# A change to a kernel

A Trainium2 kernel in raw Bass. Each change is traced through the code before it is run; then its result is given, and at the end why.

## The inputs

From the reference program:

~~~python
D_MODEL = 2048
BATCH = 1
SEQ = 256
DEPTH = 2
N_EVEN = (DEPTH + 1) // 2
N_ODD = DEPTH // 2
RMS_EPS = 1e-6
HG_HEADS = 8
HG_KDIM = 128
HG_VDIM = D_MODEL // 2 // HG_HEADS
HG_CHUNK = 64
HG_K_TOTAL = HG_HEADS * HG_KDIM
HG_V_TOTAL = HG_HEADS * HG_VDIM
SB_HEADS = 8
SB_HEAD_DIM = D_MODEL // 2 // SB_HEADS
SB_BLOCK = 128
SB_TOTAL = SB_HEADS * SB_HEAD_DIM
AB_SIZES = (HG_K_TOTAL, HG_K_TOTAL, HG_V_TOTAL, HG_V_TOTAL, SB_TOTAL, SB_TOTAL, SB_TOTAL)
AB_IN_DIM = sum(AB_SIZES)
AB_SPLITS = tuple(int(v) for v in np.cumsum(AB_SIZES)[:-1])
MIX_WIDTH = HG_V_TOTAL + SB_TOTAL
POOL_WINDOWS = (2, 4, 8, 16)
N_POOL_GROUPS = len(POOL_WINDOWS)
POOL_GROUP = D_MODEL // N_POOL_GROUPS
FFN_HIDDEN = -(-8 * D_MODEL // (3 * 256)) * 256
kernel_name = 'hgrn2_stickbreak_pool_hybrid'
_drawn_inputs = setup_inputs
def setup_inputs(seed: int = 0) -> dict:
    key = jax.random.key(seed)
    ks = jax.random.split(key, 14)
    f32 = jnp.float32
    nrm = lambda k, shape, fan_in: jax.random.normal(k, shape, f32) * (fan_in ** -0.5)
    return {
        'x': jax.random.normal(ks[0], (BATCH, SEQ, D_MODEL), f32),
        'mix_norm': 1.0 + 0.02 * jax.random.normal(ks[1], (DEPTH, D_MODEL), f32),
        'ffn_norm': 1.0 + 0.02 * jax.random.normal(ks[2], (DEPTH, D_MODEL), f32),
        'final_norm': 1.0 + 0.02 * jax.random.normal(ks[3], (D_MODEL,), f32),
        'ab_w_in': nrm(ks[4], (N_EVEN, D_MODEL, AB_IN_DIM), D_MODEL),
        'lb_logits': 0.1 * jax.random.normal(ks[5], (N_EVEN + 1, HG_K_TOTAL), f32),
        'hg_out_norm': 1.0 + 0.02 * jax.random.normal(ks[6], (N_EVEN, HG_VDIM), f32),
        'ab_w_out': nrm(ks[7], (N_EVEN, MIX_WIDTH, D_MODEL), MIX_WIDTH),
        'pool_w': nrm(ks[8], (N_ODD, N_POOL_GROUPS, POOL_GROUP, POOL_GROUP), POOL_GROUP),
        'pool_scale': 1.0 + 0.02 * jax.random.normal(ks[9], (N_ODD, D_MODEL), f32),
        'ffn_w_gate': nrm(ks[10], (DEPTH, D_MODEL, FFN_HIDDEN), D_MODEL),
        'ffn_w_up': nrm(ks[11], (DEPTH, D_MODEL, FFN_HIDDEN), D_MODEL),
        'ffn_w_down': nrm(ks[12], (DEPTH, FFN_HIDDEN, D_MODEL), FFN_HIDDEN),
    }
def setup_inputs(seed=0):
    import zlib
    import numpy as np
    out = dict(_drawn_inputs(seed))
    spreads = {}
    factors = {'mix_norm': 2.741,
     'ffn_norm': 3.272,
     'final_norm': 2.939,
     'lb_logits': 8.0,
     'hg_out_norm': 6.301,
     'pool_scale': 4.78}
    for name, (base, spread) in spreads.items():
        noise = np.random.default_rng([zlib.crc32(name.encode()), seed]).standard_normal(out[name].shape)
        drawn = base * np.exp(spread * noise) if base else spread * noise
        out[name] = __import__('jax').numpy.asarray(drawn.astype(out[name].dtype))
    for name, factor in factors.items():
        out[name] = (out[name] * factor).astype(out[name].dtype)
    return out
~~~

## The kernel

This version passes the check below. Parts that the changes do not touch are left out, as marked.

~~~python
from contextlib import ExitStack, contextmanager
from dataclasses import dataclass
import concourse.bass as bass
from concourse import mybir
F32 = mybir.dt.float32
F32R = mybir.dt.float32r
U32 = mybir.dt.uint32
ALU = mybir.AluOpType
ACT = mybir.ActivationFunctionType
AX = mybir.AxisListType
P = 128
TOKENS = 256
D = 2048
DT = D // P
FFN = 5632
HEADS = 8
PAIRS = HEADS // 2
EPS = 1e-6
RING = 4
AHEAD = 3
COLS = 256
DEPTH = 8
SLOT = DEPTH * COLS
QA, FA, IA, GA, QB, KB, VB = (1024 * n for n in range(7))
UNITS = (3, 2, 2, 2, 2)
WIDE = 512
WINDOWS = (2, 4, 8, 16)
GROUPS = len(WINDOWS)
SPILL = 16
HG_LINKS = 30
LEVELS = 7
S_V, J_V = (0, 12), (0, 5)
S_QK, J_QK = (4, 8, 16, 20), (1, 3, 6, 8)
HG_SLOTS, HG_JOBS = 8, 4
S_HG, J_HG = 24, 10
X_HG = 2 * PAIRS
S_OUTB, J_OUTB = S_HG + HG_SLOTS * PAIRS, J_HG + HG_JOBS * PAIRS
S_OUTA, J_OUTA = S_OUTB + 8, J_OUTB + 4
UNIT_ALL = sum(UNITS)
BLOCK, BLOCK_SUMS = 6, 4
FFN_SLOTS = 12 * UNIT_ALL + 6 * len(UNITS)
FFN_JOBS = 6 + 5 * len(UNITS)
S_FFN0, J_FFN0 = S_OUTA + 8, J_OUTA + 4
S_POOL, J_POOL = S_FFN0 + FFN_SLOTS, J_FFN0 + FFN_JOBS
S_FFN1, J_FFN1 = S_POOL + GROUPS, J_POOL + GROUPS
SLOTS, JOBS = S_FFN1 + FFN_SLOTS, J_FFN1 + FFN_JOBS
T_OUT, T_H0 = 0, 4
T_POOL = T_H0 + UNIT_ALL
T_MIX = T_POOL + 4
T_H1 = T_MIX + 4
T_HIDDEN = (T_H0, T_H1)
N_MIX0, N_FFN0, N_MIX1, N_FFN1, N_FINAL = range(5)
V_MIX, V_FFN, V_LB, V_HGN, V_ALL = 0, 32, 64, 80, 81
@dataclass
class Group:
    layer: int
    a: int
    pair: int
    blocks: tuple = ()
    x: int = 0
    ups: tuple = ()
    j_up: int = 0
    slot: int = 0
    job: int = 0
    early: tuple = ()
    down: tuple = ()
    j_down: int = 0
    @property
    def first(self):
        return self.a == 1
    @property
    def homes(self):
        return (1, 0) if self.first else (0, 1)
    @property
    def final(self):
        return self.a + 2 == UNIT_ALL
PAIR_DOWN = ((0, 0), (1, 0), (0, 1), (1, 1), (2, 0), (2, 1), (3, 0), (3, 1))
AFTER = {4: 0, 5: 1, 6: 2}
def ffn_groups(s, j, layer):
    out, u = [], 0
    for index, n in enumerate(UNITS):
        g = Group(layer, u + n - 2, len(UNITS) * layer + index)
        if g.first:
            g.slot, g.job = s, j
            s, j = s + 8, j + 2
        g.blocks, g.x = (s, s + BLOCK + 4), s + 2 * BLOCK + 4
        g.ups, g.j_up = (s + BLOCK, g.x + 2), j
        s, j = g.x + 6, j + 1
        if g.first:
            g.early = tuple((s + m, j + m) for m in range(4))
            s, j = s + 4, j + 4
        g.down, g.j_down = tuple((s + k, m, i) for k, (m, i) in enumerate(PAIR_DOWN)), j
        s, j, u = s + 8, j + 4, u + n
        out.append(g)
    return out
LAYERS = (ffn_groups(S_FFN0, J_FFN0, 0), ffn_groups(S_FFN1, J_FFN1, 1))
assert LAYERS[0][-1].down[-1][0] + 1 == S_POOL and LAYERS[1][-1].down[-1][0] + 1 == SLOTS
assert LAYERS[0][-1].j_down + 4 == J_POOL and LAYERS[1][-1].j_down + 4 == JOBS
BLOCK_OF = {k + i: (k, i) for groups in LAYERS for g in groups for k in g.blocks for i in range(BLOCK)}
@dataclass
class Place:
    at: int
    free: int
    lap: int
def places():
    free = [(s % RING, s + 1) for s in range(S_FFN0 - RING, S_FFN0)]
    laps, out, s = [S_FFN0 // RING] * RING, {}, S_FFN0
    def take():
        at, lo = free.pop(0)
        laps[at] += 1
        return Place(at, lo, laps[at])
    while s < SLOTS:
        if s in BLOCK_OF:
            out[s] = b11, b12, b22, b21 = [take() for _ in range(4)]
            free += [(b22.at, s + 3), (b11.at, s + 4), (b12.at, s + 5), (b21.at, s + 6)]
            s += BLOCK
        else:
            out[s] = [take()]
            free.append((out[s][0].at, s + 1))
            s += 1
    return out
PLACES = places()
SOURCE = (0, 0, 2, 0, 1, 3)
def split_at(t):
    return t % RING if t < S_FFN0 else (t - S_FFN0) % AHEAD
def split_free(t):
    return t + 1 - (AHEAD if t >= S_FFN0 + AHEAD else RING)
assert S_FFN0 % RING == 0
SUM_FOR = {1: 1, 3: 3, 4: 2, 5: 4}
def block_index(s0):
    return [k for groups in LAYERS for g in groups for k in g.blocks].index(s0)
STORES = ((0, 3 * WIDE, D), (2 * WIDE, 3 * WIDE, D))
class Count:
    def __init__(self, base, stride=0, i=0):
        self.base, self.stride, self.i = base, stride, i
    def __add__(self, k):
        return Count(self.base + k, self.stride, self.i)
    def times(self, k):
        return Count(self.base * k, self.stride * k, self.i)
    def lap(self):
        return Count(self.base // RING, self.stride // RING, self.i)
    @property
    def place(self):
        assert self.stride % RING == 0
        return self.base % RING
    @property
    def parity(self):
        assert self.stride % 2 == 0
        return self.base % 2
    @property
    def value(self):
        return self.base + self.i * self.stride if self.stride else self.base
def need(eng, semaphore, count):
    v = count.value if isinstance(count, Count) else count
    if not (isinstance(v, int) and v <= 0):
        eng.wait_ge(semaphore, v)
class Chain:
    def __init__(self, eng, sem):
        self.eng, self.sem, self.base, self.n, self.used = eng, sem, 0, 0, 0
    def link(self, ins):
        ins.then_inc(self.sem, 1)
        self.n += 1
    def settle(self):
        self.eng.wait_ge(self.sem, self.base + self.n)
    @contextmanager
    def loop(self, first, end, per):
        start = self.base + self.n
        with self.eng.Fori(first, end) as i:
            self.base, self.n = i * per + (start - first * per), 0
            yield i
            assert self.n == per, f"{self.n} links in a loop's body"
        self.base, self.n = start + (end - first) * per, 0
def one(tile):
    v = tile.value if isinstance(tile, Count) else tile
    return slice(v, v + 1) if isinstance(v, int) else bass.ds(v, 1)
def both(tile):
    v = tile.value
    return slice(v, v + 2) if isinstance(v, int) else bass.ds(v, 2)
def tiles_of(p):
    return both(p.times(2))
def trunk(nc, x, mix_norm, ffn_norm, final_norm, ab_w_in, lb_logits, hg_out_norm, ab_w_out,
          pool_w, pool_scale, w_gate, w_up, w_down, out):
    with ExitStack() as ctx:
        def sb(name, shape, dt=F32):
            return ctx.enter_context(nc.sbuf_tensor(name, shape, dt))
        def sem(name):
            return ctx.enter_context(nc.semaphore(name))
        def semaphores(name, n):
            return [sem(f"{name}{i}") for i in range(n)]
        raw = sb("raw", [P, RING, SLOT])
        hi = sb("hi", [P, RING, SLOT], F32R)
        lo = sb("lo", [P, RING, SLOT], F32R)
        xn = sb("xn", [P, 2, D])
        act = sb("act", [P, DT, 2, TOKENS], F32R)
        mid = sb("mid", [P, DT, 2, TOKENS], F32R)
        ident = sb("ident", [P, P])
# ... lines 197 to 213 left out
        def pair(a):
            return work[:, a:a + 512].rearrange("p (c t) -> p c t", c=2)
# ... lines 216 to 236 left out
        def sums_view(a):
            return a.rearrange("p (u d h t) -> p u d h t", u=2, d=4, h=2)
# ... lines 239 to 241 left out
        def kept_view(a):
            return work[:, a:a + 1024].rearrange("p (d h t) -> p d h t", d=4, h=2)
# ... lines 244 to 251 left out
        main = ctx.enter_context(nc.psum_tensor("main", [P, 4, 512], F32))
        aux = ctx.enter_context(nc.psum_tensor("aux", [P, 4, 512], F32))
        def start_bank(n):
            return (main if n < 4 else aux)[:, n % 4, :].rearrange("p (c t) -> p c t", c=2)
        def bank(job):
            return main[:, 2 * job.parity:2 * job.parity + 2, :]
# ... lines 258 to 286 left out
        lo_ready = sem("lo_ready")
# ... lines 288 to 328 left out
        sum_made = sem("sum_made")
# ... lines 330 to 347 left out
        def _(sp):
            x_rows = x[0].rearrange("(h p) d -> p h d", p=P)
            def load_x(c):
                sp.dma_start(xn[:, :, WIDE * c:WIDE * (c + 1)], x_rows[:, :, WIDE * c:WIDE * (c + 1)]
                             ).then_inc(x_loaded[c], 16)
            def load(s, src, depth):
                need(sp, lo_ready, s + (1 - RING))
                size = depth * src.shape[-1]
                dst = raw[:, s.place, 0:size].rearrange("p (k c) -> p k c", k=depth)
                sp.dma_start(dst, src).then_inc(raw_loaded[s.place], 16)
            def block_rows(w, row, depth, col):
                return w[row:row + depth * P, bass.ds(col, COLS)].rearrange("(k p) c -> p k c", p=P)
            def wide_rows(w, row, col, depth=4):
                return w[row:row + depth * P, col:col + WIDE].rearrange("(k p) c -> p k c", p=P)
            def first_half(a):
                return raw[:, 0, 1024 * a:1024 * (a + 1)].rearrange("p (k c) -> p k c", k=2)
# ... lines 364 to 391 left out
            def place(p, src):
                sp.wait_ge(lo_ready, p.free)
                sp.dma_start(raw[:, p.at, :].rearrange("p (k c) -> p k c", k=4), src).then_inc(raw_loaded[p.at], 16)
            def gate_block(layer, g, k):
                for p, (row, u) in zip(PLACES[g.blocks[k]], ((0, 0), (0, 1), (1, 1), (1, 0))):
                    place(p, wide_rows(w_gate[layer], WIDE * (2 * k + row), WIDE * (g.a + u)))
            def unit(w, s, u):
                for k in range(4):
                    place(PLACES[s + k][0], wide_rows(w, WIDE * k, WIDE * u))
# ... lines 401 to 489 left out
        def _(sc):
            def copy(out_, in_):
                return nc.scalar.copy(out_, in_)
            def split(s):
                need(sc, raw_loaded[s.place], (s.lap() + 1).times(16))
                need(sc, slot_used, s + (1 - RING))
                copy(hi[:, s.place, :], raw[:, s.place, :]).then_inc(hi_ready, 1)
            def prepare(t):
                if t in BLOCK_OF:
                    s0, i = BLOCK_OF[t]
                    p = PLACES[s0][SOURCE[i]]
                    if i in SUM_FOR:
                        sc.wait_ge(sum_made, BLOCK_SUMS * block_index(s0) + SUM_FOR[i])
                    else:
                        sc.wait_ge(raw_loaded[p.at], 16 * p.lap)
                else:
                    p = PLACES[t][0]
                    sc.wait_ge(raw_loaded[p.at], 16 * p.lap)
                sc.wait_ge(slot_used, split_free(t))
                copy(hi[:, split_at(t), :], raw[:, p.at, :]).then_inc(hi_ready, 1)
            def take_cross(s, job):
                need(sc, slot_used, s + 1)
                need(sc, job_emptied, job)
                copy(cross, bank(job)[:, :, TOKENS:]).then_inc(cross_ready, 1)
            def sigmoid(out_, in_, scale=1.0):
                return nc.scalar.activation(out_, in_, ACT.Sigmoid, scale=scale)
            def root(out_, in_, scale):
                return nc.scalar.activation(out_, in_, ACT.Sqrt, bias=eps[:, 0:1], scale=scale)
# ... lines 518 to 524 left out
            def h_hi_of(c):
                sc.wait_ge(x_T, c + 1)
                for d in range(4):
                    nc.scalar.mul(act[:, 4 * c + d, 0, :], start_bank(2 * c + d // 2)[:, d % 2, :],
                                  vecs[:, V_MIX + 4 * c + d:V_MIX + 4 * c + d + 1]).then_inc(h_hi, 1)
# ... lines 530 to 592 left out
                if j == 1:
                    need(sc, divided, p.times(3) + (PAIRS + 1))
                    sigmoid(k, k).then_inc(f_sig, 1)
                if j == 3:
                    need(sc, divided, p.times(3) + (PAIRS + 2))
                    sigmoid(q, xl[1]).then_inc(q_sig, 1)
                if j == 7:
                    need(sc, divided, p.times(3) + (PAIRS + 3))
                    sigmoid(vT, gate).then_inc(g_sig, 1)
            def hg_last(p, j):
                if j == 0:
                    need(sc, level_done, p.times(LEVELS + 1) + (LEVELS + 1))
                    copy(att_cross, aux[:, 2, 0:2 * P].rearrange("p (h t) -> p h t", h=2)).then_inc(cross_att, 1)
                if j == 1:
                    need(sc, hg_pv, p + 1)
                    nc.scalar.activation(xl[0], aux[:, 0, :].rearrange("p (h t) -> p h t", h=2),
                                         ACT.Square).then_inc(hg_sq, 1)
                if j == 2:
                    need(sc, hg_mean, p + 1)
                    root(suf, aux[:, 3, :].rearrange("p (h t) -> p h t", h=2), 1.0 / P).then_inc(hg_rms, 1)
                if j == 3:
                    need(sc, hg_o, p + 1)
                    copy(mid[:, tiles_of(p), 0, :], xl[0]).then_inc(hg_hi, 1)
            for j in range(HG_SLOTS):
                hg_own(Count(0), j)
                sb_after(S_HG + j)
            with sc.Fori(1, PAIRS) as i:
                for j in range(HG_SLOTS):
                    hg_own(Count(0, 1, i), j)
                    hg_last(Count(-1, 1, i), j)
            def take_hi(k, dst, gain, o=None):
                sc.wait_ge(turned, k + 1)
                if gain is None:
                    o = aux[:, 2:4, :] if o is None else o
                    copy(dst, o.rearrange("p b (d t) -> p (b d) t", t=TOKENS)).then_inc(turn_hi, 1)
                    return
                for d in range(4):
                    ins = nc.scalar.mul(dst[:, d, :], aux[:, 2 + d // 2, (d % 2) * TOKENS:(d % 2 + 1) * TOKENS],
                                        vecs[:, gain + d:gain + d + 1])
                ins.then_inc(turn_hi, 1)
            def take_hidden(layer, u, u_local, o=None):
                take_hi(T_HIDDEN[layer] + u, mid[:, 4 * u_local:4 * u_local + 4, 0, :], None, o)
            def take_x(k, m, gain):
                take_hi(k, act[:, 4 * m:4 * m + 4, 0, :], gain + 4 * m)
            def square(norm, m):
                for h in range(2):
                    need(sc, sq_done, 8 * (norm - 1) + 2 * m + h)
                    nc.scalar.activation(squares, xn[:, h, WIDE * m:WIDE * (m + 1)], ACT.Square,
                                         accum_out=ssq[:, h, m:m + 1]).then_inc(sq_done, 1)
            def row_root(norm):
                sc.wait_ge(row_sum, norm)
                root(norms[:, norm, :], norms[:, norm, :], 1.0 / D).then_inc(row_rms, 1)
            def keep_x(k, m, gain, layer):
                sc.wait_ge(turned, k + 1)
                kept = x_kept[layer][m // 2][m % 2]
                for d in range(4):
                    ins = nc.scalar.mul(kept[:, d].rearrange("p h t -> p (h t)"),
                                        aux[:, 2 + d // 2, (d % 2) * TOKENS:(d % 2 + 1) * TOKENS],
                                        vecs[:, gain + 4 * m + d:gain + 4 * m + d + 1])
                ins.then_inc(x_copied, 1)
                sc.wait_ge(x_copied, 4 * layer + m + 1)
                copy(act[:, 4 * m:4 * m + 4, 0, :], kept.rearrange("p d h t -> p d (h t)")).then_inc(turn_hi, 1)
            def sums_hi(layer, k):
                sc.wait_ge(a_sums, 2 * layer + k + 1)
                for u in range(2):
                    ins = copy(sums[k][0][:, u].rearrange("p d h t -> p (d h t)"),
                               x_kept[layer][k][u].rearrange("p d h t -> p (d h t)"))
                ins.then_inc(a_hi, 1)
            for j in range(8):
                split(Count(S_OUTB + j + RING))
                hg_last(Count(PAIRS - 1), j)
            for j in range(8):
                if j < RING:
                    split(Count(S_OUTA + j + RING))
                elif j < RING + AHEAD:
                    prepare(S_OUTA + j + RING)
                if j % 2:
                    sc.wait_ge(job_emptied, J_OUTA + j // 2 + 1)
                    square(N_FFN0, j // 2)
                elif j > 0:
                    keep_x(T_OUT + j // 2 - 1, j // 2 - 1, V_FFN, 0)
            def squash(out_, in_, norm, h, used):
                need(sc, sig_used, used)
                sigmoid(out_, in_, norms[:, norm, h:h + 1]).then_inc(gate_sig, 1)
            def unit_out(s, bank_, norm, used):
                sc.wait_ge(slot_used, s + 1)
                for h in range(2):
                    squash(sig[:, h, :], bank_[:, h, :], norm, h, used)
            def keep_up(s, g, norm):
                sc.wait_ge(slot_used, s + 1)
                sc.wait_ge(turned, T_HIDDEN[g.layer] + g.a)
                for h in range(2):
                    ins = nc.scalar.mul(g_of[:, 0, h, :], bank_b[:, h, :], norms[:, norm, h:h + 1])
                ins.then_inc(up_kept, 1)
            def start_of_layer(layer, b):
                if layer == 0:
                    if b == 0:
                        row_root(N_FFN0)
                        keep_x(T_OUT + 3, 3, V_FFN, 0)
                else:
                    if b == 0:
                        keep_x(T_MIX + 2, 2, V_FFN + DT, 1)
                        sc.wait_ge(x_mixed, GROUPS)
                        square(N_FFN1, GROUPS - 1)
                    if b == 1:
                        keep_x(T_MIX + 3, 3, V_FFN + DT, 1)
                        row_root(N_FFN1)
                if b == 2:
                    sums_hi(layer, 0)
                if b == 4:
                    sums_hi(layer, 1)
            for layer, groups in enumerate(LAYERS):
                norm = (N_FFN0, N_FFN1)[layer]
                if layer == 1:
                    for g in range(GROUPS):
                        if g == 0:
                            row_root(N_MIX1)
                        prepare(S_POOL + g + AHEAD)
                        sc.wait_ge(job_emptied, J_POOL + g + 1)
                        copy(z_halves[g % 2][:, 0], zt[g % 2]).then_inc(z_hi, 1)
                        if g == 0:
                            take_x(T_POOL + 3, 3, V_MIX + DT)
                        else:
                            if g > 1:
                                keep_x(T_MIX + g - 2, g - 2, V_FFN + DT, 1)
                            sc.wait_ge(x_mixed, g)
                            square(N_FFN1, g - 1)
                def squash_gates(g, b):
                    used = 3 * g.pair
                    if b == 0:
                        sc.wait_ge(gate_ready, 4 * g.pair + 1)
                        squash(sig[:, 0, :], c11, norm, 0, used)
                    if b == 1:
                        sc.wait_ge(gate_ready, 4 * g.pair + 2)
                        squash(sig[:, 0, :], sig[:, 1, :], norm, 1, used + 1)
                    if b == 2:
                        for h in range(2):
                            sc.wait_ge(gate_ready, 4 * g.pair + 3 + h)
                            squash(sig[:, h, :], g_of[:, 1, h, :], norm, h, used + 2)
                for g in groups:
                    if g.first:
                        for b in range(8):
                            s = g.slot + b
                            if b == 3:
                                sc.wait_ge(row_rstd, 2 * layer + 2)
                                sc.wait_ge(a_ready, 2 * layer + 1)
                                unit_out(s, bank_a, norm, 3 * g.pair)
                            prepare(s + AHEAD)
                            start_of_layer(layer, b)
                    for i in range(BLOCK):
                        prepare(g.blocks[0] + i + AHEAD)
                        if g.first and i == 2:
                            take_hidden(layer, g.a - 1, 0, bank_b)
                    for b in range(4):
                        s = g.ups[0] + b
                        if b == 3:
                            keep_up(s, g, norm)
                        prepare(s + AHEAD)
                    for i in range(BLOCK):
                        s = g.blocks[1] + i
                        if i == 0:
                            sc.wait_ge(slot_used, s + 1)
                            copy(c11, bank_x).then_inc(p1_kept, 1)
                        prepare(s + AHEAD)
                    for i in range(2):
                        prepare(g.x + i + AHEAD)
                    for b in range(4):
                        squash_gates(g, b)
                        prepare(g.ups[1] + b + AHEAD)
                        if b == 2:
                            take_hidden(layer, g.a, g.homes[0])
                    for s, _ in g.early:
                        prepare(s + AHEAD)
                    for n, (s, m, i) in enumerate(g.down):
                        if s + AHEAD < SLOTS:
                            prepare(s + AHEAD)
                        if n == 0:
                            take_hidden(layer, g.a + 1, g.homes[1])
                        if g.final and layer == 0 and n in AFTER:
                            take_x(T_POOL + AFTER[n], AFTER[n], V_MIX + DT)
                        if g.final and layer == 0 and n == 6:
                            sc.wait_ge(windows_made, 2 * GROUPS)
                            copy(window_hi, window).then_inc(window_split, 1)
                        if g.final and i == 1 and not (layer == 1 and m == 3):
                            sc.wait_ge(job_emptied, g.j_down + m + 1)
                            square((N_MIX1, N_FINAL)[layer], m)
            for h in range(2):
                sc.wait_ge(last_added, h + 1)
                sc.wait_ge(sq_done, 8 * (N_FINAL - 1) + 6 + h)
                nc.scalar.activation(squares, xn[:, h, 3 * WIDE:], ACT.Square,
                                     accum_out=ssq[:, h, 3:4]).then_inc(sq_done, 1)
                sc.wait_ge(row_sum, N_FINAL + h)
                root(norms[:, N_FINAL, h:h + 1], norms[:, N_FINAL, h:h + 1], 1.0 / D).then_inc(row_rms, 1)
            sc.wait_ge(row_rstd, N_FINAL + 2)
            sc.wait_ge(x_gained, 3)
            nc.scalar.mul(xn[:, 1, 0:2 * WIDE], xn[:, 1, 0:2 * WIDE],
                          norms[:, N_FINAL, 1:2]).then_inc(out_scaled[4], 1)
            sc.wait_ge(out_scaled[4], 1)
            sc.dma_start(out[0, P:2 * P, 0:2 * WIDE], xn[:, 1, 0:2 * WIDE]).then_inc(out_stored, 16)
        @block.vector
        def _(ve):
            V = nc.vector
            chain = Chain(ve, dve_chain)
            def mul(out_, a, b):
                return V.tensor_tensor(out_, a, b, ALU.mult)
            def split(s):
                need(ve, hi_ready, s + 1)
                V.tensor_tensor(lo[:, s.place, :], raw[:, s.place, :], hi[:, s.place, :].bitcast(F32),
                                ALU.subtract).then_inc(lo_ready, 1)
            def prepare(t):
                ve.wait_ge(hi_ready, t + 1)
                s0, i = BLOCK_OF.get(t, (t, 0))
                at = [p.at for p in PLACES[s0]]
                src = raw[:, at[SOURCE[i]], :]
                V.tensor_tensor(lo[:, split_at(t), :], src, hi[:, split_at(t), :].bitcast(F32), ALU.subtract
                                ).then_inc(lo_ready, 1)
                if t not in BLOCK_OF:
                    return
                def add(a, b):
                    V.tensor_tensor(raw[:, at[a], :], raw[:, at[a], :], raw[:, at[b], :], ALU.add
                                    ).then_inc(sum_made, 1)
                def loaded(n):
                    ve.wait_ge(raw_loaded[at[n]], 16 * PLACES[s0][n].lap)
                if i == 0:
                    loaded(1)
                    add(0, 1)
                    loaded(2)
                    add(1, 2)
                if i == 1:
                    add(0, 2)
                if i == 2:
                    loaded(3)
                    ve.wait_ge(sum_made, BLOCK_SUMS * block_index(s0) + 3)
                    add(3, 0)
            def empty(out_, s, job, crosses):
                need(ve, cross_ready, crosses + 1)
                V.tensor_tensor(out_, bank(job)[:, :, 0:TOKENS], cross, ALU.add).then_inc(job_emptied, 1)
            def divide(a, job):
                need(ve, job_emptied, job + 1)
                mul(a, a, rstd2).then_inc(divided, 1)
            def add_residual(s, bank_, m):
                need(ve, slot_used, s + 1)
                xs = xn[:, :, WIDE * m:WIDE * (m + 1)]
                V.tensor_tensor(xs, xs, bank_, ALU.add).then_inc(job_emptied, 1)
            def h_lo(c):
                for d in range(4):
                    ve.wait_ge(h_hi, 4 * c + 2 * (d // 2) + 2)
                    V.scalar_tensor_tensor(act[:, 4 * c + d, 1, :], start_bank(2 * c + d // 2)[:, d % 2, :],
                                           vecs[:, V_MIX + 4 * c + d:V_MIX + 4 * c + d + 1],
                                           act[:, 4 * c + d, 0, :].bitcast(F32), ALU.mult, ALU.subtract
                                           ).then_inc(h_ready, 1)
            h_lo(0)
            ve.wait_ge(hi_first, 1)
            V.tensor_tensor(lo[:, 0, 0:1024], raw[:, 0, 0:1024], hi[:, 0, 0:1024].bitcast(F32),
                            ALU.subtract).then_inc(lo_first, 1)
            h_lo(1)
            ve.wait_ge(hi_ready, 1)
            V.tensor_tensor(lo[:, 0, 1024:], raw[:, 0, 1024:], hi[:, 0, 1024:].bitcast(F32),
                            ALU.subtract).then_inc(lo_ready, 1)
            split(Count(1))
            h_lo(2)
            split(Count(2))
            h_lo(3)
            split(Count(3))
            split(Count(4))
            split(Count(5))
            ve.wait_ge(vecs_ready, 2)
            V.tensor_tensor(lbs[:, 1, :], vecs[:, V_LB:V_LB + HEADS], vecs[:, V_LB + HEADS:V_LB + 2 * HEADS],
                            ALU.subtract).then_inc(lb_diff, 1)
            ve.wait_ge(row_rms, 1)
            V.reciprocal(rows, rows).then_inc(row_rstd, 1)
            ve.wait_ge(row_rstd, 1)
            for h in range(2):
                V.tensor_scalar(diag[:, h, :], ident[:], rows[:, h:h + 1], None, ALU.mult).then_inc(diag_ready, 1)
            for n, sign in enumerate((1.0, -1.0)):
                V.tensor_scalar(z_scale[:, n, :], rows, sign * float(P) ** -0.5, None, ALU.mult
                                ).then_inc(z_scale_made, 1)
            def sb_after(s):
                for p in range(PAIRS):
                    done = S_QK[p] + 4
                    if s == done:
                        ve.wait_ge(sb_sig, p + 1)
                        for at in (0, P + 1 + P):
                            a, b = kp2[:, :, at:at + P], sg2[:, :, at:at + P]
                            chain.link(V.tensor_tensor(a, a, tri[:, 1:2, :].to_broadcast((P, 2, P)), ALU.max))
                            chain.link(V.tensor_tensor(b, b, tri[:, 0:1, :].to_broadcast((P, 2, P)), ALU.mult))
                        chain.settle()
                        chain.link(V.tensor_tensor_scan(cum[:, ::-1], kp[:, ::-1], reset[:, ::-1], 0.0,
                                                        ALU.mult, ALU.add))
                        chain.settle()
                        mul(sg[:, 0:2 * W2 - 1], sg[:, 0:2 * W2 - 1], cum[:, 1:2 * W2]).then_inc(w_ready, 1)
                    if s == done + 3:
                        ve.wait_ge(sb_hi, p + 1)
                        V.tensor_tensor(mid[:, 8 + 2 * p:10 + 2 * p, 1, :],
                                        aux[:, 3, :].rearrange("p (h t) -> p h t", h=2),
                                        mid[:, 8 + 2 * p:10 + 2 * p, 0, :].bitcast(F32), ALU.subtract).then_inc(sb_out, 1)
            def keep_values(dst, s, job, width):
                need(ve, slot_used, s + 1)
                for n in range(2):
                    ins = V.tensor_scalar(dst[:, :, n, :],
                                          bank(job)[:, n, 0:width].rearrange("p (h v) -> p h v", v=P),
                                          rows[:, n:n + 1], None, ALU.mult)
                    if n == 0:
                        chain.link(ins)
                ins.then_inc(job_emptied, 1)
            for v in range(2):
                for c in range(4):
                    s = S_V[v] + c
                    if v == 1 or c == 2:
                        split(Count(s + RING))
                    if c == 3:
                        need(ve, sb_pv, 2 * v)
# ... lines 905 to 926 left out
            def halves(a, lv):
                return a.rearrange("p h (n two j) -> p (h n) two j", two=2, j=1 << lv)
            def level(p, lv):
                h, n = 1 << lv, TOKENS >> lv
                X, Q, K, A, B = (halves(a, lv) for a in (xl[lv % 2], q, k, pre, suf))
# ... lines 932 to 943 left out
            def keep_level(lv):
                h = 1 << lv
                o = att_own.rearrange("p g (n two j) -> p g n two j", two=2, j=h)[:, :, :, 1, :]
                m = lmask[:, lv:lv + 1, :].rearrange("p a (n j) -> p a n j", j=h).to_broadcast((P, 4, 64 // h, h))
                d = aux[:, 1 + lv % 2, 0:4 * 64].rearrange("p (g n j) -> p g n j", g=4, j=h)
                V.copy_predicated(o, m.bitcast(U32), d).then_inc(level_kept, 1)
# ... lines 950 to 1053 left out
            def take_hidden(layer, u, u_local, o=None):
                take_lo(T_HIDDEN[layer] + u, mid[:, 4 * u_local:4 * u_local + 4, :, :], None, o)
            def take_x(k, m, gain):
                take_lo(k, act[:, 4 * m:4 * m + 4, :, :], gain + 4 * m)
            def sum_rows(norm):
                ve.wait_ge(sq_done, 8 * norm)
                V.tensor_reduce(norms[:, norm, :], ssq[:], AX.X, ALU.add).then_inc(row_sum, 1)
            def invert(norm):
                ve.wait_ge(row_rms, norm + 1)
                V.reciprocal(norms[:, norm, :], norms[:, norm, :]).then_inc(row_rstd, 1)
            def keep_x(k, m, layer):
                ve.wait_ge(turn_hi, k + 1)
                kept = x_kept[layer][m // 2][m % 2]
                V.tensor_tensor(act[:, 4 * m:4 * m + 4, 1, :], kept.rearrange("p d h t -> p d (h t)"),
                                act[:, 4 * m:4 * m + 4, 0, :].bitcast(F32), ALU.subtract).then_inc(turn_taken, 1)
            def sums_of(layer, k):
                (a11, a21), (a12, a22) = [[x_kept[layer][k][u][:, :, h, :] for h in range(2)] for u in range(2)]
                def minus(out_, a, b):
                    return V.tensor_tensor(out_, a, b, ALU.subtract)
                ve.wait_ge(turn_taken, (T_OUT, T_MIX)[layer] + 2 * k + 2)
                chain.link(minus(a22, a21, a22))
                chain.settle()
                chain.link(minus(a21, a11, a21))
                chain.settle()
                chain.link(minus(a11, a11, a22))
                chain.settle()
                minus(a12, a12, a11).then_inc(a_sums, 1)
            def sums_lo(layer, k):
                ve.wait_ge(a_hi, 2 * layer + k + 1)
                for u in range(2):
                    hi_, lo_ = (sums[k][c][:, u].rearrange("p d h t -> p (d h t)") for c in range(2))
                    ins = V.tensor_tensor(lo_, x_kept[layer][k][u].rearrange("p d h t -> p (d h t)"),
                                          hi_.bitcast(F32), ALU.subtract)
                    if u == 0:
                        chain.link(ins)
                ins.then_inc(a_ready, 1)
            def scaled(out_, in_, norm, h, by):
                return V.scalar_tensor_tensor(out_, in_, norms[:, norm, h:h + 1], by, ALU.mult, ALU.mult)
            def gate_out(layer, u, slot_of, norm, k):
                ve.wait_ge(turned, k)
                for h in range(2):
                    ve.wait_ge(gate_sig, 2 * (UNIT_ALL * layer + u) + h + 1)
                    ins = scaled(g_of[:, slot_of, h, :], bank_a[:, h, :], norm, h, sig[:, h, :])
                    if h == 0:
                        chain.link(ins)
                ins.then_inc(job_emptied, 1)
            def up_out(s, slot_of, norm):
                need(ve, slot_used, s + 1)
                chain.settle()
                for h in range(2):
                    ins = scaled(g_of[:, slot_of, h, :], bank_b[:, h, :], norm, h, g_of[:, slot_of, h, :])
                    if h == 0:
                        chain.link(ins)
                ins.then_inc(job_emptied, 1)
            def keep_z(g):
                s = Count(S_POOL + g)
                need(ve, slot_used, s + 1)
                need(ve, mix_done, g - 1)
                for h in range(2):
                    ins = V.scalar_tensor_tensor(zt[g % 2][:, h, :], (bank_a, bank_b)[g % 2][:, h, :],
                                                 norms[:, N_MIX1, h:h + 1], across[:, WIDE * g:WIDE * (g + 1)],
                                                 ALU.mult, ALU.mult)
                    if h == 0:
                        chain.link(ins)
                ins.then_inc(job_emptied, 1)
            def split_z(g):
                ve.wait_ge(z_hi, g + 1)
                Z = z_halves[g % 2]
                V.tensor_tensor(Z[:, 1], zt[g % 2], Z[:, 0].bitcast(F32), ALU.subtract).then_inc(z_lo, 1)
            def mix_in(g):
                ve.wait_ge(mix_done, g + 1)
                xs = xn[:, :, WIDE * g:WIDE * (g + 1)]
                V.tensor_tensor(xs, xs, aux[:, 0:2, :], ALU.add).then_inc(x_mixed, 1)
            for j in range(8):
                if j == 0:
                    ve.wait_ge(level_done, (LEVELS + 1) * PAIRS - 1)
                    ve.wait_ge(level_kept, LEVELS * PAIRS - 1)
                if j % 2:
                    add_residual(Count(S_OUTB + j), bank(Count(J_OUTB + j // 2)), j // 2)
                split(Count(S_OUTB + j + RING))
                hg_last(Count(PAIRS - 1), j)
            ve.wait_ge(job_emptied, J_OUTA)
            for j in range(8):
                if j % 2:
                    add_residual(Count(S_OUTA + j), bank(Count(J_OUTA + j // 2)), j // 2)
                if j < RING:
                    split(Count(S_OUTA + j + RING))
                elif j < RING + AHEAD:
                    prepare(S_OUTA + j + RING)
                if j % 2 == 0 and j > 0:
                    keep_x(T_OUT + j // 2 - 1, j // 2 - 1, 0)
            def start_of_layer(layer, b, norm):
                if layer == 0:
                    if b == 0:
                        sum_rows(norm)
                        keep_x(T_OUT + 3, 3, 0)
                        invert(norm)
                else:
                    if b == 0:
                        keep_x(T_MIX + 2, 2, 1)
                        mix_in(GROUPS - 1)
                    if b == 1:
                        keep_x(T_MIX + 3, 3, 1)
                        sum_rows(norm)
                        invert(norm)
                if b == 1:
                    sums_of(layer, 0)
                if b == 2:
                    sums_lo(layer, 0)
                if b == 3:
                    sums_of(layer, 1)
                if b == 4:
                    sums_lo(layer, 1)
            for layer, groups in enumerate(LAYERS):
                norm = (N_FFN0, N_FFN1)[layer]
                if layer == 1:
                    ve.wait_ge(scale_loaded, 16)
                    for g in range(GROUPS):
                        if g > 0:
                            keep_z(g)
                            prepare(S_POOL + g + AHEAD)
                            split_z(g)
                            mix_in(g - 1)
                            if g > 1:
                                keep_x(T_MIX + g - 2, g - 2, 1)
                        else:
                            sum_rows(N_MIX1)
                            invert(N_MIX1)
                            ve.wait_ge(row_rstd, N_MIX1 + 1)
                            keep_z(g)
                            prepare(S_POOL + g + AHEAD)
                            split_z(g)
                            take_x(T_POOL + 3, 3, V_MIX + DT)
                def combine(g, b):
                    c21, e = sig[:, 1, :], g_of[:, 1, 1, :]
                    u0 = 2 * (UNIT_ALL * layer + g.a)
                    if b == 0:
                        ve.wait_ge(slot_used, g.x + 2)
                        V.tensor_tensor(c11, bank_x, c11, ALU.add).then_inc(gate_ready, 1)
                        chain.settle()
                        V.tensor_tensor(c21, bank_q4, e, ALU.subtract).then_inc(gate_ready, 1)
                        V.tensor_tensor(g_of[:, 1, 0, :], g_of[:, 1, 0, :], bank_q3, ALU.add).then_inc(gate_ready, 1)
                        V.tensor_tensor(e, bank_q5, e, ALU.add).then_inc(gate_ready, 1)
                        ve.wait_ge(gate_sig, u0 + 1)
                        scaled(sig[:, 0, :], c11, norm, 0, sig[:, 0, :]).then_inc(gates_out, 1)
                        ve.wait_ge(up_kept, g.pair + 1)
                        ve.wait_ge(gates_out, g.pair + 1)
                        mul(g_of[:, 0, 0, :], g_of[:, 0, 0, :], sig[:, 0, :]).then_inc(sig_used, 1)
                    if b == 1:
                        ve.wait_ge(gate_sig, u0 + 2)
                        chain.link(scaled(c21, c21, norm, 1, sig[:, 0, :]))
                        chain.settle()
                        mul(g_of[:, 0, 1, :], g_of[:, 0, 1, :], c21).then_inc(sig_used, 1)
                    if b == 2:
                        for h in range(2):
                            ve.wait_ge(gate_sig, u0 + 3 + h)
                            ins = scaled(g_of[:, 1, h, :], g_of[:, 1, h, :], norm, h, sig[:, h, :])
                            if h == 0:
                                chain.link(ins)
                        ins.then_inc(sig_used, 1)
                for g in groups:
                    e = g_of[:, 1, 1, :]
                    if g.first:
                        for b in range(8):
                            s = g.slot + b
                            if b == 3:
                                ve.wait_ge(row_rstd, norm + 1)
                                gate_out(layer, g.a - 1, 1, norm, T_HIDDEN[layer])
                            if b == 7:
                                ve.wait_ge(job_emptied, g.job + 1)
                                up_out(s, 1, norm)
                            prepare(s + AHEAD)
                            start_of_layer(layer, b, norm)
                    for i in range(BLOCK):
                        prepare(g.blocks[0] + i + AHEAD)
                        if g.first and i == 2:
                            take_hidden(layer, g.a - 1, 0, bank_b)
                    for b in range(4):
                        prepare(g.ups[0] + b + AHEAD)
                    for i in range(BLOCK):
                        prepare(g.blocks[1] + i + AHEAD)
                    prepare(g.x + AHEAD)
                    ve.wait_ge(p1_kept, g.pair + 1)
                    ve.wait_ge(slot_used, g.x + 1)
                    chain.link(V.tensor_tensor(e, bank_q6, c11, ALU.subtract))
                    prepare(g.x + 1 + AHEAD)
                    chain.settle()
                    chain.link(V.tensor_tensor(g_of[:, 1, 0, :], bank_q5, e, ALU.add))
                    chain.link(V.tensor_tensor(e, e, bank_p7, ALU.subtract))
                    for b in range(4):
                        s = g.ups[1] + b
                        combine(g, b)
                        if b == 3:
# ... lines 1247 to 1295 left out
        def _(pe):
            mm = nc.tensor.matmul
            def slot(s, job, rhs, k0, depth, first, last):
                if first:
                    need(pe, job_emptied, job + (-1))
                need(pe, lo_ready, s + 1)
                for c in range(2):
                    for n in range(depth):
                        at = n * COLS + c * P
                        mm(bank(job)[:, c, :], hi[:, s.place, at:at + P], rhs[:, k0 + n, :, :],
                           start=(first and n == 0), stop=False)
                        ins = mm(bank(job)[:, c, TOKENS:], lo[:, s.place, at:at + P], rhs[:, k0 + n, 0, :],
                                 start=False, stop=(last and n == depth - 1))
                ins.then_inc(slot_used, 1)
            def turn(out_, in_):
                return nc.tensor.transpose(out_, in_, ident[:])
            def turn_x(c):
                pe.wait_ge(x_loaded[c], 16)
                for d in range(4):
                    for h in range(2):
                        ins = turn(start_bank(2 * c + d // 2)[:, d % 2, h * P:(h + 1) * P],
                                   xn[:, h, (4 * c + d) * P:(4 * c + d + 1) * P])
                ins.then_inc(x_T, 1)
            def weigh(o, v0, v1, a00, a01, a11):
                mm(o[:, 0:P], v0, a00, start=True, stop=False)
                mm(o[:, P:2 * P], v0, a01, start=False, stop=False)
                return mm(o[:, P:2 * P], v1, a11, start=False, stop=True)
# ... lines 1323 to 1362 left out
            def wide_job(s, job, lhs, k0, first, last):
                if first:
                    need(pe, job_emptied, job - 1)
                wide(s, bank(Count(job)), lhs, k0, first, last)
            def product(s, o, a, first, last):
                pe.wait_ge(hi_ready, s + 1)
                at = split_at(s)
                for c in range(2):
                    for n in range(4):
                        mm(o, a[c][:, n, :], hi[:, at, n * WIDE:(n + 1) * WIDE],
                           start=(first and c == 0 and n == 0), stop=False)
                pe.wait_ge(lo_ready, s + 1)
                for n in range(4):
                    ins = mm(o, a[0][:, n, :], lo[:, at, n * WIDE:(n + 1) * WIDE], start=False,
                             stop=(last and n == 3))
                ins.then_inc(slot_used, 1)
            def wide_tiles(s, job, lhs, k0, tiles):
                at = split_at(s)
                for n in tiles:
                    w_hi, w_lo = (a[:, at, n * WIDE:(n + 1) * WIDE] for a in (hi, lo))
                    for h in range(2):
                        o = bank(Count(job))[:, h, :]
                        t_hi, t_lo = (lhs[:, k0 + n, c, h * P:(h + 1) * P] for c in range(2))
                        mm(o, t_hi, w_hi, start=(n == 0), stop=False)
                        mm(o, t_hi, w_lo, start=False, stop=False)
                        ins = mm(o, t_lo, w_hi, start=False, stop=False)
                return ins
# ... lines 1390 to 1441 left out
            def level(p, lv):
# ... lines 1443 to 1446 left out
                X = xl[lv % 2]
# ... lines 1448 to 1506 left out
            def turn_wide(k, src, o=None):
                need(pe, turn_taken, k)
                for d in range(4):
                    for h in range(2):
                        at = (d % 2) * TOKENS + h * P
                        ins = turn((aux[:, 2:4, :] if o is None else o)[:, d // 2, at:at + P],
                                   src[:, h, d * P:(d + 1) * P])
                ins.then_inc(turned, 1)
            def turn_hidden(layer, u, slot_of, o=None):
                turn_wide(T_HIDDEN[layer] + u, g_of[:, slot_of], o)
            def turn_xn(k, m):
                turn_wide(k, xn[:, :, WIDE * m:WIDE * (m + 1)])
            def mix(g):
# ... lines 1520 to 1523 left out
                Z = z_halves[g % 2]
# ... lines 1525 to 1540 left out
            def a_tiles(r, h):
                return [act[:, 4 * r:4 * r + 4, c, h * P:(h + 1) * P] for c in range(2)]
            def sum_tiles(k, u, h):
                return [sums[k][c][:, u, :, h, :] for c in range(2)]
            def gate_block(g, k):
                s, start, end = g.blocks[k], k == 0, k == 1
                product(s, bank_x, a_tiles(2 * k, 0), start, end)
                product(s + 1, bank_q5, sum_tiles(k, 1, 1), start, end)
                product(s + 2, bank_q3, sum_tiles(k, 1, 0), start, end)
                if k == 0 and g.first:
                    pe.wait_ge(job_emptied, g.job + 2)
                    turn_hidden(g.layer, g.a - 1, 1, bank_b)
                product(s + 3, bank_q6, sum_tiles(k, 0, 0), start, end)
                product(s + 4, bank_p7, sum_tiles(k, 0, 1), start, end)
                product(s + 5, bank_q4, a_tiles(2 * k + 1, 1), start, end)
            def start_of_layer(layer, b):
                if layer == 0 and b == 0:
                    pe.wait_ge(job_emptied, J_FFN0)
                    turn_xn(T_OUT + 3, 3)
                if layer == 1 and b == 0:
                    pe.wait_ge(x_mixed, GROUPS - 1)
                    turn_xn(T_MIX + 2, 2)
                    mix(GROUPS - 1)
                if layer == 1 and b == 1:
                    pe.wait_ge(x_mixed, GROUPS)
                    turn_xn(T_MIX + 3, 3)
# ... lines 1567 to 1647 left out
_INS = ["x", "mix_norm", "ffn_norm", "final_norm", "ab_w_in", "lb_logits", "hg_out_norm", "ab_w_out",
        "pool_w", "pool_scale", "ffn_w_gate", "ffn_w_up", "ffn_w_down"]
def kernel(**inputs):
# ... lines 1651 to 1655 left out
    for name in _INS:
        a = np.ascontiguousarray(inputs[name])
        arrays[f"in_{name}"] = a
        args.append(nc.dram_tensor(f"in_{name}", a.shape, mybir.dt.from_np(a.dtype), kind="ExternalInput").ap())
    args.append(nc.dram_tensor("out_0", (1, TOKENS, D), F32, kind="ExternalOutput").ap())
# ... lines 1661 to 1663 left out
~~~

## The check

Each version is built for the chip and then run in the instruction-level simulator with its race detector on. The run must end, and the outputs must be finite and agree with the reference within bounds. A version can fail by a data race, a semaphore race, a deadlock, NaN or inf, wrong values, a read of memory that it has not written, or a refusal by the build. The simulator fills memory that was never written with NaN and refuses most reads of bytes that still belong to an earlier tile.

## Change 1, to the kernel above

~~~diff
--- before.py
+++ after.py
@@ -671,6 +671,8 @@
                     square(N_FFN0, j // 2)
                 elif j > 0:
                     keep_x(T_OUT + j // 2 - 1, j // 2 - 1, V_FFN, 0)
+                if j == 7:
+                    sums_hi(0, 0)
             def squash(out_, in_, norm, h, used):
                 need(sc, sig_used, used)
                 sigmoid(out_, in_, norms[:, norm, h:h + 1]).then_inc(gate_sig, 1)
@@ -697,9 +699,9 @@
                     if b == 1:
                         keep_x(T_MIX + 3, 3, V_FFN + DT, 1)
                         row_root(N_FFN1)
-                if b == 2:
-                    sums_hi(layer, 0)
-                if b == 4:
+                if b == 1 and layer == 1:
+                    sums_hi(1, 0)
+                if b == 2 + layer:
                     sums_hi(layer, 1)
             for layer, groups in enumerate(LAYERS):
                 norm = (N_FFN0, N_FFN1)[layer]
@@ -820,7 +822,7 @@
                     add(1, 2)
                 if i == 1:
                     add(0, 2)
-                if i == 2:
+                if i == 3:
                     loaded(3)
                     ve.wait_ge(sum_made, BLOCK_SUMS * block_index(s0) + 3)
                     add(3, 0)
@@ -1142,6 +1144,10 @@
                     prepare(S_OUTA + j + RING)
                 if j % 2 == 0 and j > 0:
                     keep_x(T_OUT + j // 2 - 1, j // 2 - 1, 0)
+                if j == 6:
+                    sums_of(0, 0)
+                if j == 7:
+                    sums_lo(0, 0)
             def start_of_layer(layer, b, norm):
                 if layer == 0:
                     if b == 0:
@@ -1156,13 +1162,13 @@
                         keep_x(T_MIX + 3, 3, 1)
                         sum_rows(norm)
                         invert(norm)
-                if b == 1:
-                    sums_of(layer, 0)
-                if b == 2:
-                    sums_lo(layer, 0)
-                if b == 3:
+                    if b == 0:
+                        sums_of(1, 0)
+                    if b == 1:
+                        sums_lo(1, 0)
+                if b == 1 + layer:
                     sums_of(layer, 1)
-                if b == 4:
+                if b == 2 + layer:
                     sums_lo(layer, 1)
             for layer, groups in enumerate(LAYERS):
                 norm = (N_FFN0, N_FFN1)[layer]
~~~

### Trace

1. The diff, hunk by hunk.
- Scalar, OUTA loop: `sums_hi(0, 0)` is added at `j == 7`. It reads `x_kept[0][0]`, writes `sums[0][0]`, waits on `a_sums`, increments `a_hi`.
- Scalar `start_of_layer`: `sums_hi(1, 0)` moves from b 2 to b 1. `sums_hi(layer, 1)` moves from b 4 to b `2 + layer`.
- Vector `prepare`: `loaded(3)`, the wait on `sum_made` and `add(3, 0)` move from `i == 2` to `i == 3`. They touch `raw[at[3]]`, `raw[at[0]]`, `sum_made`.
- Vector, OUTA loop: `sums_of(0, 0)` at j 6 and `sums_lo(0, 0)` at j 7.
- Vector `start_of_layer`: `sums_of(1, 0)` at b 0, `sums_lo(1, 0)` at b 1, `sums_of(layer, 1)` at b `1 + layer`, `sums_lo(layer, 1)` at b `2 + layer`.

2. Can scalar's `sums_hi(0, 0)` hang? It waits `a_sums >= 1`. Vector at j 6 first runs `keep_x(T_OUT + 2, 2, 0)`, which waits `turn_hi >= 3`. Scalar supplies that at its own j 6, before j 7. `sums_of(0, 0)` then waits `turn_taken >= 0 + 0 + 2`, met by vector's `keep_x` at j 2 and j 4. Vector at j 7 waits `a_hi >= 1`, which scalar gives after `square(N_FFN0, 3)`. The later `row_root(N_FFN0)` needs `row_sum`, which needs `sq_done` 8, all issued before `sums_hi`. There is no cycle.

3. Does the in-place `sums_of(0, 0)` overwrite tiles still being read? Scalar's copy out of `kept` increments `turn_hi`, and vector waited for 2 of those. Vector's own reads increment `turn_taken`, and `ve.wait_ge(turn_taken, ...)` asks for 2. Both readers of m 0 and m 1 are finished.

4. Is the target `sums[0]` free at scalar j 7? Its definition is among the left-out lines, so an alias cannot be excluded by name. In time, scalar has just passed `sc.wait_ge(job_emptied, J_OUTA + j // 2 + 1)`, which is J_OUTA + 4. `add_residual` gave that after `slot_used` S_OUTA + 8, so the OUTA matmuls, with their reads of `mid`, are complete. No printed line uses a sums buffer between this point and the old place.

5. Layer 0, second half. Vector b 0 does `keep_x(T_OUT + 3, 3, 0)`, so `turn_taken` is 4 before `sums_of(0, 1)` at b 1. Scalar at b 2 waits `a_sums >= 2`, and vector at b 2 waits `a_hi >= 2`. Scalar b 3 needs `a_ready >= 1`, already given in OUTA. The counts still name k 0 first and k 1 second.

6. Layer 1. Vector b 0 runs `keep_x(T_MIX + 2, 2, 1)`, then `mix_in(3)`, which waits `mix_done >= 4`, then `sums_of(1, 0)`. So `a_sums` 3 comes only after the last mix finished, and scalar's `sums_hi(1, 0)` at b 1 cannot overtake PE's reads of `z_halves`. At b 1 scalar does `keep_x`, `row_root`, `sums_hi`, while vector does `keep_x`, `sum_rows`, `invert`, `sums_lo`. The waits of scalar and vector on each other here point to work of b 0 or to an item of the other list that does not wait for them. At b 2 vector gives `a_sums` 4. At b 3 scalar first passes `a_ready >= 3`, given at vector b 1, and then runs `sums_hi(1, 1)`. Vector b 3 gets its `gate_sig` from `unit_out`, which precedes that, and then `a_hi` 4. This closes too.

7. Now `prepare`, on the first block. S_OUTB = 24 + 32 = 56, S_OUTA = 64, S_FFN0 = 72. The first group takes slots 72 to 79 and has block 80. `places()` starts with free places 0, 1, 2, 3. Slots 72 to 75 take 0 to 3 and slots 76 to 79 take them again. Block 80 gets b11 = 0, b12 = 1, b22 = 2, b21 = 3. Afterwards `free` is (2, 83), (0, 84), (1, 85), (3, 86).

8. Do the sums still reach their readers? t = 80 issues `add(0, 1)` and `add(1, 2)`, sums 1 and 2. t = 81 issues `add(0, 2)`, sum 3. t = 82 now adds nothing. t = 83 issues `add(3, 0)`, sum 4. `SUM_FOR` asks sum 3 for t = 83 and sum 4 for t = 85, in that same order. Vector's t = 83 waits `hi_ready >= 84`, for which scalar needs only sum 3, so there is no deadlock. The value in b21 would also be right, provided raw place 0 still holds its sum.

9. Does place 0 hold it until the add has read it? `add(3, 0)` is `V.tensor_tensor(raw[:, at[3], :], raw[:, at[3], :], raw[:, at[0], :], ALU.add)`, so it reads `raw[:, 0, :]`. In `prepare(83)` the earlier instruction writes `lo` from the same place with `.then_inc(lo_ready, 1)`, bringing `lo_ready` to 84. The add is issued after it.

10. Who writes place 0 next? Slots 86 to 89 are `g.ups[0]` to `g.ups[0] + 3`. Slot 86 pops (2, 83) and slot 87 pops (0, 84). For 87 the sync engine runs `sp.wait_ge(lo_ready, p.free)` with 84, then `sp.dma_start(raw[:, p.at, :]...)` into `raw[:, 0, :]`. That wait is met when the t = 83 subtraction completes, before `add(3, 0)` has completed. Before the change the add was issued at t = 82, ahead of the subtraction that raises `lo_ready` to 84, so the wait covered it.

11. Could another line order the two? `place` has no wait on `sum_made`. Slot 86's DMA waits only for 83. `raw_loaded` is incremented by the DMAs and not waited for in `place`. The add's own waits are `loaded(3)` on place 3 and `sum_made >= 3`, and neither concerns the new DMA. Vector's queue order relates the add to the subtraction but does not hold back a DMA issued from sync. The DMA's fixed latency near 2 µs, in the Trainium skill's DMA page, makes stale data unlikely in practice, but latency is not ordering; the page makes completion semaphores the ordering. The write of `raw[:, 0, :]` and its read by `add(3, 0)` are unordered.

12. Does it recur? Each block appends `(b11.at, s + 4)`, and a following slot takes it, so the same pair returns. Block 80 is the first. b21, free at s + 6, is safe, since `add(3, 0)` is issued before the t = 85 subtraction. b12 and b22 are not touched by the moved add.

13. Weighing. The moved sums-of-activations work closes by its semaphores as far as the printed lines show. The moved `add(3, 0)` reads a raw place after the count that releases it to the sync engine's next load. That holds on every schedule as a missing order, and a race detector should report it at slot 87's load. Finite wrong values would need a late add and come second. The expected result is a data race on `raw`.

Verdict before the run: it fails with a data race (chance of passing: 4 in 100).

### Result

The version failed with a data race.

~~~text
RaceCondition: Single-core race (core 0)
WRITE(raw) without proper synchronization with prior op READ(raw) which is DVE instruction #415, but this WRITE is only synchronized with DVE instructions through #414. The current op is SDMA packets on HWDGE queue of SP (qSPDynamicHW) engines 0,1,2,3,4,5,6,7,8,9,10,11,12,13,14,15 (#91 on engine 0).
Prior Instruction I-3373 : DVE TensorTensor wait:S[sum_made]>=3 out=[dt.float32@raw_set+6144:[[8192, 128], [1, 2048]]] in=[dt.float32@raw_set+6144:[[8192, 128], [1, 2048]], dt.float32@raw_set:[[8192, 128], [1, 2048]]] op=AluOpType.add  update:S[sum_made]++1
Current Instruction I-236 :  SP DMACopy wait:S[lo_ready]>=84 out=[dt.float32@raw_set:[[8192, 128], [512, 4], [1, 512]]] in=[dt.float32@in_ffn_w_up_set+2884096:[[5632, 128], [720896, 4], [1, 512]]] queue=qSPDynamicHW mode=Copy oob_is_err=True cce_op=AluOpType.bypass single_packet=False ant_dge_precooked=True  update:S[raw_loaded0]+=16
~~~

## Trying a fix

Steps 9 to 12 already found this fault: DVE #415 is add(3, 0) reading raw place 0, while slot 87's load waits only for lo_ready 84, which #414, the t = 83 subtraction, supplies. The release must count an increment issued after the add; lo_ready s + 5 does so and keeps the move.

~~~diff
--- before.py
+++ after.py
@@ -113,5 +113,5 @@
         if s in BLOCK_OF:
             out[s] = b11, b12, b22, b21 = [take() for _ in range(4)]
-            free += [(b22.at, s + 3), (b11.at, s + 4), (b12.at, s + 5), (b21.at, s + 6)]
+            free += [(b22.at, s + 3), (b11.at, s + 5), (b12.at, s + 5), (b21.at, s + 6)]
             s += BLOCK
         else:
~~~

For block 80, slot 87 now waits for lo_ready 85, raised by the t = 84 subtraction behind add(3, 0) in vector's queue. That subtraction needs only b12, already loaded, so no wait cycle forms. Places and laps stay unchanged, and every block gets the same cure. The remaining risk is a fault hidden behind the first: the earlier sums in layer 1 may meet an alias in left-out definitions. The printed waits make that unlikely. Chance of passing: 86 in 100.

The patched version passed the check.

The run confirms the cure: slot 87's load is now ordered behind `add(3, 0)`; the patched version was not run on a chip. "must count an increment issued after the add" is too strict, since a wait on the add's own `sum_made` would serve. "needs only b12" is false: scalar's split for t = 84 also waits for `sum_made` 2 and `slot_used` 82. Both come from work on slots before 87, so neither waits for slot 87's load. The alias risk was a guess at left-out lines.

## Why change 1 failed

The rule comes from the code and the message: a free count must be raised by the last reader itself or by something ordered after it, such as a later compute instruction on that in-order queue. Before the change the add was issued at `i == 2`, ahead of the t = 83 subtraction, so `(b11.at, s + 4)` covered it.

A chip could be harmed too. Per the Trainium skill's DMA page, HWDGE's first byte comes after about 0.6 µs, and its VectorE page measures about 2.3 µs for an fp32 `tensor_tensor` of 2048 elements, so the load can overwrite elements still to be read.

The trace in hindsight. The trace's forecast was right. Steps 9 and 10 decided it, with the same semaphore value, place and instructions as the message.

Step 11 is false in "fixed latency near 2 µs" making "stale data unlikely": most of that time is completion receipt; the first byte comes after about 0.6 µs, and the add runs about 2.3 µs. The danger is new data read too early. The words "would need a late add" in step 13 fail for the same reason: the add need not be late.

Step 8 is false in "scalar needs only sum 3": scalar's split for t = 83 also waits for `slot_used` 81. Its finding of no deadlock stands.

Step 4 could not see the left-out definitions of the sums buffers. The patched version keeps the moved sums work and the moved add and passes, so the simulator has no objection to steps 2 to 6 there.

To carry over. When a read of a ring place is moved later on its queue, recount the semaphore value that frees the place: it must be raised by the moved read itself or by something ordered after it, such as a later compute instruction on the same queue, and not by an instruction before it.
